# A change to a kernel

A Trainium2 kernel in raw Bass. Each change is traced through the code before it is run; then its result is given, and at the end why.

## The inputs

From the reference program:

~~~python
D_MODEL = 2048
BATCH = 1
SEQ = 256
DEPTH = 1
N_BRANCH = 4
BRANCH_W = D_MODEL // N_BRANCH
NSA_HEADS = 8
NSA_KV_GROUPS = 2
NSA_HEAD_DIM = BRANCH_W // NSA_HEADS
CMP_LEN = 32
CMP_STRIDE = 16
SLC_BLOCK = 64
SLC_TOP_N = 16
WIN = 512
Q_BLOCK = 128
S5_GROUP = 16
S5_GROUPS = BRANCH_W // S5_GROUP
S5_STATE = 64
POOL_WINDOWS = (2, 4, 8, 16)
POOL_GROUPS = len(POOL_WINDOWS)
POOL_GROUP = BRANCH_W // POOL_GROUPS
RET_HEADS = 4
RET_HEAD_DIM = BRANCH_W // RET_HEADS
RET_CHUNK = 128
D_FF = 4 * D_MODEL
PLE_DIM = 256
NORM_EPS = 1e-6
NEG_INF = -1e30
FORCE_BONUS = 1e4
NSA_Q_COLS = NSA_HEADS * NSA_HEAD_DIM
NSA_KV_COLS = 6 * NSA_KV_GROUPS * NSA_HEAD_DIM
NSA_GATE_COLS = 3 * NSA_HEADS
SPLIT_SIZES = (NSA_Q_COLS, NSA_KV_COLS, NSA_GATE_COLS, BRANCH_W, BRANCH_W,
               BRANCH_W, BRANCH_W, BRANCH_W, BRANCH_W, N_BRANCH * D_MODEL)
IN_COLS = sum(SPLIT_SIZES)
kernel_name = "hybrid_nsa_s5_pool_retention_block"
~~~

The reference program's inputs, by name, type and shape:

~~~text
x: float32 [1, 256, 2048]
p: float32 [1, 1, 256, 256]
g_mix: float32 [1, 2048]
w_in: float32 [1, 2048, 12568]
w_cmp_k: float32 [1, 32, 64, 64]
w_cmp_v: float32 [1, 32, 64, 64]
s5_a_re: float32 [1, 32, 64]
s5_a_im: float32 [1, 32, 64]
s5_log_dt: float32 [1, 32]
s5_b_re: float32 [1, 32, 64, 16]
s5_b_im: float32 [1, 32, 64, 16]
s5_c_re: float32 [1, 32, 16, 64]
s5_c_im: float32 [1, 32, 16, 64]
s5_d: float32 [1, 512]
s5_w_glu: float32 [1, 512, 1024]
pool_w: float32 [1, 4, 128, 128]
pool_scale: float32 [1, 512]
w_branch: float32 [1, 4, 512, 2048]
w_out: float32 [1, 2048, 2048]
g_mlp: float32 [1, 2048]
w_mlp_up: float32 [1, 2048, 8192]
w_mlp_down: float32 [1, 8192, 2048]
w_ple_gate: float32 [1, 2048, 2048]
w_ple_proj: float32 [1, 256, 2048]
g_final: float32 [2048]
~~~

## The kernel

This version passes the check below. Parts that the changes do not touch are left out, as marked.

~~~python
import math
from contextlib import ExitStack
import numpy as np
import concourse.bass as bass
from concourse import mybir
F32 = mybir.dt.float32
F32R = mybir.dt.float32r
ALU = mybir.AluOpType
ACT = mybir.ActivationFunctionType
AX_X = mybir.AxisListType.X
P = 128
D = 2048
S = 256
TT = S // P
KT = D // P
CW = 512
TK = 2
NCH = D // CW
TPU = KT // TK
BW = D // 4
NH, NG, DH = 8, 2, 64
R = NH // NG
NCMP = (S - 32) // 16 + 1
CP = 32
RH, RD = 4, 128
SG, SN, SC = 32, 64, 16
ST = SG * SN // P
TH = P
EPS = 1e-6
NEG = -1e30
FF = 4 * D
NFG = FF // D
PD = 256
KV0 = 0
Q0 = KV0 + 6 * NG * DH
NG0 = Q0 + NH * DH
S50 = NG0 + 3 * NH
PL0 = S50 + BW
RQ0 = PL0 + BW
RK0 = RQ0 + BW
RV0 = RK0 + BW
RG0 = RV0 + BW
ZS = RG0 + BW
NZ = -(-ZS // CW)
ZLAST = ZS - (NZ - 1) * CW
U_MG = NZ
U_GP = U_MG + 4 * NCH
U_BR = U_GP + 1
U_WO = U_BR + NCH
U_FF = U_WO + NCH
U_PG = U_FF + NFG * 2 * NCH
U_END = U_PG + NCH
TILES = U_END * TPU
T_MG = U_MG * TPU
G_MG = NZ
G_GP = G_MG + 4 * NCH
G_BR = G_GP + 2 + NCH
G_WO = G_BR + 4 * NCH
G_FF = G_WO + NCH
G_PG = G_FF + NFG * 2 * NCH
TP_RET, TP_GLU, TP_M = 0, 1, 2
TP_H = TP_M + NCH
TP_FF = TP_H + NCH
TP_P = TP_FF + NFG * NCH
X_LOADS = [(0, TPU - 1), (1, 1)]
X_SQUARES = [(0, TPU - 1), (1, 2)]
X_SCALED = 4
RING = 4
AHEAD = RING - 1
WARM = 2
LOADED = 7
A_BAND, A_POOL, A_SEL, A_QTR, A_KTR, A_CS, A_PCT = 2, 4, 6, 7, 8, 9, 13
A_HEAD = [14 + 4 * i for i in range(NH)]
A_TURN = [A_KTR, A_HEAD[1] + 3, A_HEAD[4] + 3]
A_MOVE = [A_KTR + 1 + i for i in range(4)]
HEAD_MOVES = {2: (1, 0), 3: (1, 2), 5: (2, 0), 6: (2, 2)}
A_RTR = A_HEAD[-1] + 5
A_RS = [A_RTR + 2 + i for i in range(RH)]
A_U5 = A_RS[-1] + 1
A_RQUAD = A_U5 + 2
A_S5 = [A_RQUAD + 2 + 8 * n for n in range(8)]
A_END = 4 * NCH * TPU
LEAD, BETWEEN = TPU - 2, 2
ENTRY = [(0, j) for j in range(LEAD)] + [(1, j) for j in range(BETWEEN)]\
    + [(0, j) for j in range(LEAD, TPU)] + [(1, j) for j in range(BETWEEN, TPU)]
def place(n, j):
    return ENTRY[n * TPU + j] if n < 2 else (n, j)
def lag(n):
    return BETWEEN - 1 if n == 1 else 0
def lag_mlp(n, first):
    return (lag(n) if first else 0) if n < NCH else lag(n - NCH)
def place_mlp(n, j, first):
    if n < NCH:
        return place(n, j) if first else (n, j)
    m, kj = place(n - NCH, j)
    return NCH + m, kj
def hybrid_layer(nc, a, out):
    ctx = ExitStack()
    with ctx:
        offset = [-(-nc.sbuf_base // 32) * 32]
        names = [0]
        def at(off, shape, dt=F32):
            names[0] += 1
            return nc.alloc_sbuf_tensor_at(f"sb{names[0]}", [P, *shape], dt, offset=off).ap()
        def size(shape):
            return 4 * int(np.prod(shape))
        class Region:
            def __init__(self, off, nbytes):
                self.off, self.end = off, off + nbytes
            def __call__(self, *shape, dt=F32):
                off, self.off = self.off, -(-(self.off + size(shape)) // 32) * 32
                assert self.off <= self.end, (self.off, self.end)
                return at(off, shape, dt)
        def region(nbytes):
            off = offset[0]
            offset[0] += nbytes
            return off, nbytes
        KB = 1024
        always = Region(*region(54 * KB))
        ra = region(32 * KB)
        rb = region(32 * KB)
        rc = region(ZS * 2 * 4)
        rd = region(nc.sbuf_top - offset[0] - 32)
        raw = always(RING, TK * CW)
        whi = always(RING, TK * CW, dt=F32R)
        wlo = always(RING, TK * CW, dt=F32R)
        ident = always(P)
        g_mix = always(KT)
        g_mlp = always(KT)
        s5_d = always(4)
        rstd = always(3, TT)
        ssq = always(3, TT)
        ssq_last = always(TT, NCH + 1)
        p_raw = always(TK, S)
        s5p = always(3, ST)
        small = always(40, ST)
        r = Region(*ra)
        u_hi, u_lo = r(KT, S, dt=F32R), r(KT, S, dt=F32R)
        r = Region(*ra)
        v_hi, v_lo = r(KT, S, dt=F32R), r(KT, S, dt=F32R)
# ... lines 141 to 222 left out
        acc = [ctx.enter_context(nc.psum_tensor(f"ps{i}", [P, 2 * CW], F32)) for i in range(2)]
        side = ctx.enter_context(nc.psum_tensor("ps2", [P, 4 * CW], F32))
        aux = [side[:, 2 * i * CW:2 * (i + 1) * CW] for i in range(2)]
        def sem(name):
            return ctx.enter_context(nc.semaphore(name))
# ... lines 228 to 280 left out
        sg = {n: sem(n) for n in (
            "pool_band pool_copied pool_mixed pool_hi pool_lo "
            "cmp_tr cmp_copied cmp_sum cmp_sb xg_zero xg_sum xg_sb q_tr q_sb k_tr k_sb "
            "ngate_done cs_done cs_sub cs_exp pc_done pc_tr pc_sb "
            "sc_done sc_max sc_exp sc_scaled pt_tr pt_sb pv_done nsa_hi nsa_lo "
            "rot_done lane_done moved rs_done rs_dec ry_done ry_ssq ry_var ry_std rgate_done ret_done "
            "s5_dt s5_arg s5_exp s5_th s5_sin bu_done bu_used sh_done c_done y5_done y5_gelu y5_hi y5_lo "
            "sq_done merged_done").split()}
        C = CW
        HC = C // 2
        def cols(w, r0, c0, width=C):
            rows = slice(r0, r0 + TK * P) if isinstance(r0, int) else bass.ds(r0, TK * P)
            cs = slice(c0, c0 + width) if isinstance(c0, int) else bass.ds(c0, width)
            return w[rows, cs].rearrange("(k p) n -> p k n", p=P)
        def load_tile(sp, u, j, src, width=C):
            if not isinstance(u, int) or u * TPU + j >= RING:
                sp.wait_ge(lo_done, u * TPU + (j - RING + 1))
            s = j % RING
            sp.dma_start(raw[:, s, :].rearrange("p (k n) -> p k n", k=TK)[:, :, 0:width], src)\
                .then_inc(raw_in[s], 16)
        def split_hi(act, u, j):
            if isinstance(u, int) and u * TPU + j >= TILES:
                return
            act.wait_ge(raw_in[j % RING], u * (16 * TPU // RING) + 16 * (j // RING + 1))
            if not isinstance(u, int) or u * TPU + j >= RING:
                act.wait_ge(tile_used, u * TPU + (j - RING + 1))
            act.activation(whi[:, j % RING, :], raw[:, j % RING, :], ACT.Copy).then_inc(hi_done, 1)
        def split_lo(eng, u, j):
            if isinstance(u, int) and u * TPU + j >= TILES:
                return
            eng.wait_ge(hi_done, u * TPU + (j + 1))
            eng.tensor_tensor(wlo[:, j % RING, :], raw[:, j % RING, :], whi[:, j % RING, :].bitcast(F32),
                              ALU.subtract).then_inc(lo_done, 1)
# ... lines 314 to 318 left out
            s = j % RING
            for k in range(TK):
                w_h = whi[:, s, k * C:k * C + width]
                w_l = wlo[:, s, k * C:k * C + width]
                for tt in range(TT):
                    o = acc[par][:, tt * C:tt * C + width]
                    xh = x_hi[:, kt + k, tt * P:(tt + 1) * P]
                    xl = x_lo[:, kt + k, tt * P:(tt + 1) * P]
                    pe.matmul(o, xh, w_h, start=first and k == 0, stop=False)
                    pe.matmul(o, xh, w_l, start=False, stop=False)
                    mm = pe.matmul(o, xl, w_h, start=False, stop=last and k == TK - 1)
            mm.then_inc(tile_used, 1)
        def group_ready(eng, u, j):
            eng.wait_ge(tile_used, u * TPU + (j + 1))
        def quad_in(pe, n, par, src):
            if not isinstance(n, int) or n >= 2:
                pe.wait_ge(tp_lo, n - 1)
            for k in range(4):
                for tt in range(TT):
                    mm = pe.transpose(aux[par][:, k * S + tt * P:k * S + (tt + 1) * P], src(k, tt), ident[:, :])
            mm.then_inc(tp_in, 1)
        def quad_hi(act, n, par, dst, scale=None):
            act.wait_ge(tp_in, n + 1)
            if scale is None:
                act.activation(dst.rearrange("p k t -> p (k t)"), aux[par][:, :], ACT.Copy).then_inc(tp_hi, 1)
                return
            for k in range(4):
                i = act.activation(dst[:, k, :], aux[par][:, k * S:(k + 1) * S], ACT.Copy, scale=scale[:, k:k + 1])
            i.then_inc(tp_hi, 1)
        def quad_lo(v, n, par, dst, hi, scale=None):
            v.wait_ge(tp_hi, n + 1)
            if scale is None:
                v.tensor_tensor(dst.rearrange("p k t -> p (k t)"), aux[par][:, :],
                                hi.rearrange("p k t -> p (k t)").bitcast(F32), ALU.subtract).then_inc(tp_lo, 1)
                return
            for k in range(4):
                i = v.scalar_tensor_tensor(out=dst[:, k, :], in0=aux[par][:, k * S:(k + 1) * S],
                                           scalar=scale[:, k:k + 1], in1=hi[:, k, :].bitcast(F32),
                                           op0=ALU.mult, op1=ALU.subtract)
            i.then_inc(tp_lo, 1)
        def strips(v, par, src):
            for tt in range(TT):
                dst = aux[1 - par][:, :].rearrange("p (r t k n) -> p t k r n", r=4, t=TT, k=4)[:, tt]
                ins = v.transpose(dst, src(tt).rearrange("p (k r m) -> p k r m", k=4, r=4))
            ins.then_inc(strips_done, 1)
        def blocks(act, n, par, lo, hi):
            if lo == 0:
                act.wait_ge(strips_done, n + (1 - TP_GLU))
            for i in range(lo, hi):
                q, r = i // 4, i % 4
                dst = aux[par][32 * r:32 * r + 32, :].rearrange("p (k t m) -> p t k m", k=4, t=TT)[:, :, :, 32 * q:32 * q + 32]
                src = aux[1 - par][32 * q:32 * q + 32, r * S:(r + 1) * S].rearrange("p (t k m) -> p t k m", t=TT, k=4)
                ins = act.activation(dst, src, ACT.Copy)
            if hi == 16:
                ins.then_inc(tp_in, 1)
        turned_cols = [S50, RQ0, RK0]
        def turn_cols(v, n):
            if n:
                v.wait_ge(sg["moved"], n)
            for tt in range(TT):
                dst = lane[:].rearrange("p (r t k n) -> p t k r n", r=4, t=TT, k=4)[:, tt]
                c0 = turned_cols[n]
                ins = v.transpose(dst, z[:, tt, c0:c0 + BW].rearrange("p (k r m) -> p k r m", k=4, r=4))
            ins.then_inc(sg["lane_done"], 1)
        def move_cols(act, n, part):
            if part == 0:
                act.wait_ge(sg["lane_done"], n + 1)
            c0 = turned_cols[n]
            for i in range(4 * part, 4 * part + 4):
                q, r = i // 4, i % 4
                dst = z[32 * r:32 * r + 32, :, c0:c0 + BW].rearrange("p t (k m) -> p t k m", k=4)[:, :, :, 32 * q:32 * q + 32]
                src = lane[32 * q:32 * q + 32, r * S:(r + 1) * S].rearrange("p (t k m) -> p t k m", t=TT, k=4)
                ins = act.activation(dst, src, ACT.Copy)
            if part == 3:
                ins.then_inc(sg["moved"], 1)
        def turned_part(n, k, tt):
            return z[:, tt, turned_cols[n] + k * P:turned_cols[n] + (k + 1) * P]
        def turned_both(n, k):
            return z[:, :, turned_cols[n] + k * P:turned_cols[n] + (k + 1) * P]
        def features(x, tt, k):
            return x[:, tt, k * P:(k + 1) * P]
        def interleaved(step):
            at_tile = [0]
            def until(n):
                while at_tile[0] < min(n, A_END):
                    step(at_tile[0])
                    at_tile[0] += 1
            return until
        gate_mem = nc.dram_tensor("gate_mem", (4 * NCH, P, TT * CW), F32, kind="Internal").ap()
        block = ctx.enter_context(nc.Block())
        @block.sync
        def _(sp):
            def first_tile(j):
                if j >= RING:
                    sp.wait_ge(lo_done, j - RING + 1)
                for k in range(TK):
                    row = (j * TK + k) * P
                    sp.dma_start(raw[:, j % RING, k * C:(k + 1) * C], a["w_mix"][row:row + P, 0:C])\
                        .then_inc((raw_in if k else first_in)[j % RING], 16)
            for i in range(NZ):
                width = C if i < NZ - 1 else ZLAST
                for j in range(TPU):
                    if i == 0:
                        sp.dma_start(xt[:, TK * j:TK * (j + 1), :], cols(a["xt"], j * TK * P, 0, S))\
                            .then_inc(xt_in[j], 16)
                        first_tile(j)
                    else:
                        load_tile(sp, i, j, cols(a["w_mix"], j * TK * P, i * C, width), width)
                    if (i, j) in X_LOADS:
                        tt = X_LOADS.index((i, j))
                        sp.dma_start(xin[:, tt, :], a["x"][tt * P:(tt + 1) * P, :]).then_inc(x_in[tt], 16)
                if i == 1:
                    sp.dma_start(s5p[:, :, :], a["s5p"]).then_inc(const_in, 16)
                    sp.dma_start(ident[:, :], a["ident"]).then_inc(const_in, 16)
                    sp.dma_start(g_mlp[:, :], a["g_mlp"]).then_inc(const_in, 16)
                    sp.dma_start(s5_d[:, :], a["s5_d"]).then_inc(const_in, 16)
                    sp.dma_start(p_raw[:, :, :], a["pt"].rearrange("(k p) t -> p k t", p=P)).then_inc(p_in, 16)
                if i == 3:
                    sp.wait_ge(x_lo, TPU)
                    sp.wait_ge(ssq_done, TT)
                    sp.dma_start(w_cmp[:, :, :], a["w_cmp"]).then_inc(cmp_in, 16)
                    sp.dma_start(cmp_sel[:, :, :], a["cmp_sel"]).then_inc(cmp_in, 16)
                    sp.dma_start(pool_s[:, :], a["pool_scale"]).then_inc(pool_in, 16)
                if i == 4:
                    sp.dma_start(band[:, :, :, :], a["band"]).then_inc(pool_in, 16)
                if i == 5:
                    sp.dma_start(w_pool[:, :, :], a["w_pool"].rearrange("g c d -> c g d")).then_inc(pool_in, 16)
            def gate_tile(t):
                i, j = t // TPU, t % TPU
                load_tile(sp, U_MG + i, j, cols(a["w_in"], j * TK * P, ZS + (i % 4) * D + (i // 4) * C))
                if j == LOADED and i:
                    gate_store(i - 1)
            def gate_store(i):
                sp.wait_ge(grp_free, 2 * (G_MG + i + 1))
                sp.dma_start(gate_mem[i], gstage[:, i % 2, :]).then_inc(gate_out[i % 2], 16)
            until = interleaved(gate_tile)
            until(A_QTR + LOADED)
            sp.wait_ge(sg["pool_lo"], 1)
            sp.wait_ge(sg["cmp_sum"], 1)
# ... lines 458 to 466 left out
            for j in range(TPU):
                if j < 4:
                    src = cols(a["w_glu"], (j % 2) * TK * P, (1 - j // 2) * C)
                else:
                    src = cols(a["w_pp"], 0, (j - 4) * C)
                load_tile(sp, U_GP, j, src)
            gate_store(4 * NCH - 1)
            def gate_load(n, b):
                sp.dma_start(gates[:, b, :], gate_mem[4 * n + b]).then_inc(gate_in[b], 16)
# ... lines 476 to 494 left out
            def mlp_loads(g, first):
                for n in range(2 * NCH):
                    for j in range(TPU):
                        m, kj = place_mlp(n, j, first)
                        src = cols(a["w_up"], kj * TK * P, g * D + m * C) if n < NCH else\
                            cols(a["w_down"], g * D + kj * TK * P, (m - NCH) * C)
                        load_tile(sp, g * (2 * NCH) + (U_FF + n), j, src)
            mlp_loads(0, True)
            with sp.Fori(1, NFG) as g:
# ... lines 504 to 509 left out
            def store(tt, c0, c1):
                sp.dma_start(out[tt * P:(tt + 1) * P, c0:c1], h[:, tt, c0:c1]).then_inc(out_sem, 16)
# ... lines 512 to 520 left out
        def _(pe):
# ... lines 522 to 549 left out
            def gate_tile(t):
                i, j = t // TPU, t % TPU
                products(pe, U_MG + i, j, G_MG + i, (G_MG + i) % 2, u_hi, u_lo, j * TK, j == 0, j == TPU - 1)
# ... lines 553 to 591 left out
            def q_pairs(c0, o):
                for tt in range(TT):
                    mm = pe.transpose(o[:, tt * P:(tt + 1) * P], z[:, tt, c0:c0 + P], ident[:, :])
                return mm
            def q_block(hd, half):
                return hd // 2 if half == hd % 2 else NH // 2 + (hd + 1) // 2
            until(A_QTR)
            pe.wait_ge(sg["pool_lo"], 1)
            for k in range(4):
                mm = q_pairs(Q0 + k * P, aux[0][:, k * S:(k + 1) * S])
            mm.then_inc(sg["q_tr"], 1)
            until(A_KTR)
            for g in range(NG):
                for tt in range(TT):
# ... lines 606 to 611 left out
            for k in range(4):
                mm = q_pairs(Q0 + k * P - DH, aux[0][:, k * S:(k + 1) * S])
            mm.then_inc(sg["q_tr"], 1)
            def cmp_scores(rr):
                for g in range(NG):
                    for tt in range(TT):
                        o = tt * C + (g * R + rr) * CP
                        mm = pe.matmul(aux[1][:, o:o + CP],
                                       q_t[tt * DH:(tt + 1) * DH, q_block(2 * rr + g, tt), tt * P:(tt + 1) * P],
                                       kc_t[tt * DH:(tt + 1) * DH, g, :], start=True, stop=True)
                return mm
            def scores(hd):
                if hd >= 1:
                    pe.wait_ge(sg["sc_exp"], 4 * hd)
                for tt in (1, 0):
                    n = (tt + 1) * P
                    for i in range(2):
                        o = i * C + (0 if tt else S)
                        mm = pe.matmul(aux[0][:, o:o + n],
                                       q_t[i * DH:(i + 1) * DH, q_block(hd, i), tt * P:(tt + 1) * P],
                                       k_t[i * DH:(i + 1) * DH, hd % 2, 0:n], start=True, stop=True)
                mm.then_inc(sg["sc_done"], 1)
# ... lines 634 to 648 left out
            for hd in range(NH):
                until(A_HEAD[hd] + 3)
                pe.wait_ge(sg["sc_scaled"], hd + 1)
                if hd == 0:
# ... lines 653 to 656 left out
                for n, (i, b) in enumerate(blocks):
                    src = prob[:, hd % 2, :]
                    s0 = 4 * P + i * P if b == 0 else i * 2 * P + (b - 1) * P
                    o = aux[1][:, n * P:(n + 1) * P] if n < 4 else aux[0][:, (n - 4) * C + 3 * P:(n - 3) * C]
                    mm = pe.transpose(o, src[:, s0:s0 + P], ident[:, :])
                mm.then_inc(sg["pt_tr"], 1)
                until(A_HEAD[hd] + 4)
                pe.wait_ge(sg["pt_sb"], 2 * hd + 2)
                if hd + 1 < NH:
# ... lines 666 to 682 left out
            def ret_scores(hd):
                if hd >= 2:
                    pe.wait_ge(sg["rs_dec"], hd - 1)
                b = (hd % 2) * C
                pe.matmul(aux[0][:, b:b + S].rearrange("p (t n) -> p t n", t=TT), turned_part(2, hd, 0),
                          turned_both(1, hd), start=True, stop=True)
                pe.matmul(aux[0][:, b + S:b + 3 * P], turned_part(2, hd, 1), turned_part(1, hd, 1),
                          start=True, stop=True).then_inc(sg["rs_done"], 1)
            until(A_RS[0])
            pe.wait_ge(sg["moved"], 3)
            pe.wait_ge(sg["nsa_lo"], 2)
            ret_scores(0)
# ... lines 695 to 712 left out
            def s5_inputs(n):
                q, hf = n // TT, n % TT
                for im in range(2):
                    for i in range(4):
                        o = i * C + im * P
                        mm = pe.matmul(side[:, o:o + P], s5_b[32 * i:32 * i + 32, q, im, :],
                                       turned_part(0, q, hf)[32 * i:32 * i + 32, :], start=True, stop=True)
                mm.then_inc(sg["bu_done"], 1)
            def s5_outputs(n):
                q, hf = n // TT, n % TT
                if n == 0:
                    pe.wait_ge(s5_in, 16)
                pe.wait_ge(sg["sh_done"], n + 1)
                for i in range(4):
                    o = aux[1][32 * i:32 * i + 32, (q % 2) * C + 2 * P + hf * P:(q % 2) * C + 3 * P + hf * P]
                    pe.matmul(o, s5_c[:, 0, 4 * q + i, :], vr[:, n % 2, i, :], start=True, stop=False)
                    mm = pe.matmul(o, s5_c[:, 1, 4 * q + i, :], vi[:, n % 2, i, :], start=False, stop=True)
                mm.then_inc(sg["c_done"], 1)
# ... lines 731 to 765 left out
            def mlp_group(g, first, final):
                for n in range(2 * NCH):
                    up = n < NCH
                    for j in range(TPU):
                        m, kj = place_mlp(n, j, first)
                        if first and m == 0 and kj in (0, TPU - 2):
                            pe.wait_ge(tp_lo, TP_H + (NCH if kj else NCH - 1))
                        if m == NCH and kj in (0, TPU - 2):
                            pe.wait_ge(tp_lo, g * NCH + (TP_FF + (NCH if kj else NCH - 1)))
                        products(pe, g * (2 * NCH) + (U_FF + n), j, g * (2 * NCH) + (G_FF + m), (G_FF + m) % 2,
                                 v_hi if up else f_hi, v_lo if up else f_lo, kj * TK, kj == 0, kj == TPU - 1)
# ... lines 777 to 803 left out
        def _(act):
            act.dma_start(g_mix[:, :], a["g_mix"]).then_inc(g_in, 16)
            act.wait_ge(zeros_done, 1)
            act.activation(rstd[:, 0, 0:1], z[:, 0, 0:1], ACT.Copy)
            act.wait_ge(g_in, 16)
            def first_split(j):
                for k in range(TK):
                    act.wait_ge((raw_in if k else first_in)[j % RING], 16 * (j // RING + 1))
                    if j >= RING and k == 0:
                        act.wait_ge(tile_used, j - RING + 1)
                    act.activation(whi[:, j % RING, k * C:(k + 1) * C], raw[:, j % RING, k * C:(k + 1) * C], ACT.Copy)\
                        .then_inc(hi_done if k else first_hi, 1)
            def x_high(j):
                act.wait_ge(xt_in[j], 16)
                for k in range(TK * j, TK * (j + 1)):
                    i = act.activation(u_hi[:, k, :], xt[:, k, :], ACT.Copy, scale=g_mix[:, k:k + 1])
                i.then_inc(x_hi, 1)
            def leave(i):
                group_ready(act, i, TPU - 1)
                width = C if i < NZ - 1 else ZLAST
                act.activation(z[:, 0, i * C:i * C + width], acc[i % 2][:, 0:width], ACT.Copy,
                               scale=rstd[:, 0, 0:1]).then_inc(grp_free, 1)
            for j in range(TPU):
                x_high(j)
                first_split(j)
            for i in range(NZ):
                for j in range(TPU):
                    if (i, j) in X_SQUARES:
                        tt = X_SQUARES.index((i, j))
                        act.wait_ge(x_in[tt], 16)
                        act.activation(xsq[:, tt, :], xin[:, tt, :], ACT.Square, accum_out=ssq[:, 0, tt:tt + 1])\
                            .then_inc(ssq_done, 1)
                    if (i, j) == (1, X_SCALED):
                        act.wait_ge(var_done, 1)
                        act.activation(rstd[:, 0, :], ssq[:, 0, :], ACT.Sqrt).then_inc(std_done, 1)
                        act.wait_ge(rstd_done, 1)
                        leave(0)
                    if i or j + AHEAD >= TPU:
                        split_hi(act, i, j + AHEAD)
                if i:
                    leave(i)
                if i == 2:
                    act.wait_ge(const_in, 64)
                    act.activation(small[:, 0, :], s5p[:, 2, :], ACT.Exp).then_inc(sg["s5_dt"], 1)
                if i == 3:
                    act.wait_ge(sg["s5_arg"], 1)
                    act.activation(small[:, 2, :], small[:, 1, :], ACT.Exp).then_inc(sg["s5_exp"], 1)
                if i == 4:
                    act.wait_ge(sg["s5_th"], 1)
                    act.activation(small[:, 8, :], small[:, 6, :], ACT.Sin).then_inc(sg["s5_sin"], 1)
                    act.activation(small[:, 9, :], small[:, 7, :], ACT.Sin).then_inc(sg["s5_sin"], 1)
            def gate_tile(t):
                i, j = t // TPU, t % TPU
                split_hi(act, U_MG + i, j + AHEAD)
                if j == TPU - 1:
                    group_ready(act, U_MG + i, j)
                    if i >= 2:
                        act.wait_ge(gate_out[i % 2], 16 * (i // 2))
                    for tt in range(TT):
                        act.activation(gstage[:, i % 2, tt * C:(tt + 1) * C],
                                       acc[(G_MG + i) % 2][:, tt * C:(tt + 1) * C],
                                       ACT.Sigmoid, scale=rstd[:, 0, tt:tt + 1]).then_inc(grp_free, 1)
            until = interleaved(gate_tile)
            until(A_BAND)
            act.wait_ge(sg["pool_band"], 1)
            act.activation(pool_t[:, :, :].rearrange("p g t -> p (g t)"), aux[0][:, :], ACT.Copy)\
                .then_inc(sg["pool_copied"], 1)
            until(A_POOL)
            act.wait_ge(sg["pool_mixed"], 1)
            for g in range(4):
                act.activation(o_hi[:, 8 + g, :], aux[0][:, g * S:(g + 1) * S], ACT.Copy, scale=pool_s[:, g:g + 1])\
                    .then_inc(sg["pool_hi"], 1)
            def q_heads(half):
                act.wait_ge(sg["q_tr"], half + 1)
                if half:
                    act.activation(q_t[:, NH, :], aux[1][:, S:2 * S], ACT.Copy, scale=DH ** -0.5)
                act.activation(q_t[:, 4 * half:4 * half + 4, :].rearrange("p k t -> p (k t)"), aux[0][:, :], ACT.Copy,
                               scale=DH ** -0.5).then_inc(sg["q_sb"], 1)
            until(A_QTR)
            q_heads(0)
            until(A_KTR)
            act.wait_ge(sg["k_tr"], 1)
            act.activation(k_t[:, :, :].rearrange("p k t -> p (k t)"), aux[1][:, C:2 * C], ACT.Copy).then_inc(sg["k_sb"], 1)
            q_heads(1)
            act.activation(ngate[:, :, :], z[:, :, NG0:NG0 + 3 * NH], ACT.Sigmoid).then_inc(sg["ngate_done"], 1)
            for part in range(2):
                until(A_MOVE[part])
                move_cols(act, 0, part)
            until(A_CS + 2)
            act.wait_ge(sg["cs_sub"], 1)
            act.activation(pc[:, :, :, :].rearrange("p t h n -> p (t h n)"),
                           pc[:, :, :, :].rearrange("p t h n -> p (t h n)"), ACT.Exp).then_inc(sg["cs_exp"], 1)
            for part in range(2, 4):
                until(A_MOVE[part])
                move_cols(act, 0, part)
            for hd in range(NH):
                turn, part = HEAD_MOVES.get(hd, (0, 0))
                if turn:
                    until(A_HEAD[hd])
                    move_cols(act, turn, part)
                until(A_HEAD[hd] + 1)
                act.wait_ge(sg["sc_max"], hd + 1)
                if hd >= 2:
                    act.wait_ge(sg["pt_tr"], hd - 1)
                for n, (o, w) in enumerate(((0, S), (S, S), (C, P), (C + P, P))):
                    src = n % 2 * C + n // 2 * S
                    act.activation(prob[:, hd % 2, o:o + w], aux[0][:, src:src + w], ACT.Exp, bias=stat[:, hd, n:n + 1],
                                   accum_out=stat[:, hd, 4 + n:5 + n]).then_inc(sg["sc_exp"], 1)
                if turn:
                    until(A_HEAD[hd] + 2)
                    move_cols(act, turn, part + 1)
                until(A_HEAD[hd] + 3)
                act.wait_ge(sg["pt_tr"], hd + 1)
                if hd >= 2:
                    act.wait_ge(sg["pv_done"], hd // 2)
                act.activation(prob_t[:, hd % 2, 0:C], aux[1][:, 0:C], ACT.Copy).then_inc(sg["pt_sb"], 1)
                act.activation(prob_t[:, hd % 2, C:6 * P].rearrange("p (i k) -> p i k", i=2),
                               aux[0][:, :].rearrange("p (i k) -> p i k", i=2)[:, :, 3 * P:4 * P], ACT.Copy)\
                    .then_inc(sg["pt_sb"], 1)
                if hd % 4 == 3:
                    until(A_HEAD[hd] + 4)
                    act.wait_ge(sg["pv_done"], hd // 2 + 1)
                    k = hd // 4 * 2
                    act.activation(o_hi[:, k:k + 2, :].rearrange("p k t -> p (k t)"), aux[1][:, C:2 * C], ACT.Copy)\
                        .then_inc(sg["nsa_hi"], 1)
                    act.wait_ge(sg["nsa_lo"], hd // 4 + 1)
            until(A_RTR)
            act.activation(rgate[:, :, :], z[:, :, RG0:RG0 + BW], ACT.Silu).then_inc(sg["rgate_done"], 1)
            for hd in range(RH):
                until(A_RS[hd] + 1)
                act.wait_ge(sg["ry_done"], hd + 1)
                for tt in range(TT):
                    if hd or tt:
                        act.wait_ge(sg["ry_ssq"], hd * TT + tt)
                    act.activation(rjunk[:, :], aux[1][:, tt * C + hd * P:tt * C + (hd + 1) * P], ACT.Square,
                                   accum_out=rstat[:, 0, tt * RH + hd:tt * RH + hd + 1]).then_inc(sg["ry_ssq"], 1)
            act.wait_ge(sg["ry_var"], 1)
            act.activation(rstat[:, 1, :], rstat[:, 0, :], ACT.Sqrt).then_inc(sg["ry_std"], 1)
            until(A_RQUAD)
            act.wait_ge(sg["ret_done"], 1)
            quad_hi(act, TP_RET, 1, o_hi[:, 12:16, :])
            for q in range(4):
                until(A_S5[2 * q + 2] + 6 if q < 3 else A_S5[7] + 10)
                act.wait_ge(sg["y5_done"], q + 1)
                act.activation(y5[:, :], y5[:, :], ACT.Gelu_apprx_tanh).then_inc(sg["y5_gelu"], 1)
                act.wait_ge(sg["y5_gelu"], q + 1)
                act.activation(y_hi[:, q, :], y5[:, :], ACT.Copy).then_inc(sg["y5_hi"], 1)
            act.wait_ge(p_in, 16)
            act.wait_ge(sg["bu_done"], 4 * TT)
            act.activation(p_hi[:, :, :], p_raw[:, :, :], ACT.Copy).then_inc(pt_hi, 1)
            until(A_END)
            def turned(t, n, par):
                if 1 <= t <= 3:
                    blocks(act, n, par, (0, 5, 10)[t - 1], (5, 10, 16)[t - 1])
            for j in range(TPU):
                split_hi(act, U_GP, j + AHEAD)
                if j == 1:
                    group_ready(act, U_GP, 1)
                    act.activation(glu_s, acc[G_GP % 2][:, :], ACT.Sigmoid).then_inc(grp_free, 2)
                turned(j - 3, TP_GLU, 1)
            quad_hi(act, TP_GLU, 1, o_hi[:, 4:8, :])
            def merged_hi(n):
                quad_hi(act, TP_M + n, n % 2, m_hi[:, 4 * n:4 * n + 4, :])
            def hidden_hi(k):
                quad_hi(act, TP_H + k, (TP_H + k) % 2, v_hi[:, 4 * k:4 * k + 4, :], g_mlp[:, 4 * k:4 * k + 4])
            def last_hi(k):
                quad_hi(act, TP_P + k, (TP_P + k) % 2, v_hi[:, 4 * k:4 * k + 4, :])
            for n in range(NCH):
                for j in range(TPU):
                    split_hi(act, U_BR + n, j + AHEAD)
                    if n:
                        turned(j, TP_M + n - 1, (n - 1) % 2)
                    if j == 4 and n:
                        merged_hi(n - 1)
            for n in range(NCH):
# ... lines 979 to 1007 left out
                            turned(t, TP_P + n - NCH - 1, (TP_P + n - NCH - 1) % 2)
                        if t == 4 and 1 <= n <= NCH:
                            quad_hi(act, g * NCH + (TP_FF + n - 1), (TP_FF + n - 1) % 2, f_hi[:, 4 * n - 4:4 * n, :])
                        if first and n == 0 and t == 4:
                            hidden_hi(NCH - 1)
                            for tt in range(TT):
                                if tt:
                                    act.wait_ge(ssq_done, TT + tt)
                                act.activation(junk[:, :], h[:, tt, :], ACT.Square, accum_out=ssq[:, 1, tt:tt + 1])\
                                    .then_inc(ssq_done, 1)
                        if first and n == 0 and j == TPU - 1:
                            act.wait_ge(var_done, 2)
                            act.activation(rstd[:, 1, :], ssq[:, 1, :], ACT.Sqrt).then_inc(std_done, 1)
                            act.wait_ge(rstd_done, 2)
                        if final and t == 4 and n > NCH:
                            last_hi(n - NCH - 1)
            mlp_group(0, True, False)
            with act.Fori(1, NFG - 1) as g:
                mlp_group(g, False, False)
            mlp_group(NFG - 1, False, True)
            def last_squares(n):
                for tt in range(TT):
                    act.wait_ge(h_done, TT * n + tt + 1)
                    act.activation(pp[:, tt, n * C:(n + 1) * C], h[:, tt, n * C:(n + 1) * C], ACT.Square,
                                   accum_out=ssq_last[:, tt, n:n + 1]).then_inc(last_ssq, 1)
            for n in range(NCH):
                for j in range(TPU):
                    split_hi(act, U_PG + n, j + AHEAD)
                    m, kj = place(n, j)
                    if m < NCH - 1 and kj == TPU - 1:
                        group_ready(act, U_PG + n, j)
                        for tt in range(TT):
                            act.activation(pgate[:, m, tt * C:(tt + 1) * C], acc[(G_PG + m) % 2][:, tt * C:(tt + 1) * C],
                                           ACT.Sigmoid).then_inc(grp_free, 1)
                    if n == 0:
                        turned(j, TP_P + NCH - 1, (TP_P + NCH - 1) % 2)
                    if n == 0 and j == 4:
                        last_hi(NCH - 1)
                    if n and j == 4:
                        last_squares(n - 1)
            for tt in range(TT):
                act.wait_ge(half_summed, tt + 1)
                for i in range(2):
                    c0 = tt * C + i * HC
                    act.activation(pgate[:, NCH - 1, c0:c0 + HC], acc[(G_PG + NCH - 1) % 2][:, c0:c0 + HC],
                                   ACT.Sigmoid).then_inc(half_gated, 1)
                act.activation(pgate[:, tt, 0:1], rstd[:, 1, 0:1], ACT.Sqrt)
                for i in range(2):
                    c0 = (NCH - 1) * C + i * HC
                    act.wait_ge(half_added, 2 * tt + i + 1)
                    act.activation(pp[:, tt, c0:c0 + HC], h[:, tt, c0:c0 + HC], ACT.Square,
                                   accum_out=ssq_last[:, tt, NCH - 1 + i:NCH + i]).then_inc(half_ssq, 1)
                act.wait_ge(half_var, tt + 1)
                act.activation(rstd[:, 2, tt:tt + 1], ssq[:, 2, tt:tt + 1], ACT.Sqrt).then_inc(half_std, 1)
                if tt == 0:
                    act.activation(pgate[:, 2, 0:1], rstd[:, 1, 0:1], ACT.Sigmoid)
            act.wait_ge(half_rstd, TT)
            act.wait_ge(half_weighted, TT)
            for n in range(2, NCH):
                hc = h[:, 1, n * C:(n + 1) * C]
                act.activation(hc, hc, ACT.Copy, scale=rstd[:, 2, 1:2]).then_inc(out_act, 1)
        @block.gpsimd
        def _(gp):
            gp.memset(z[:, 0, 0:C], 0.0).then_inc(zeros_done, 1)
        @block.vector
        def _(v):
            done = [0]
            def link(ins):
                done[0] += 1
                ins.then_inc(dve, 1)
                v.wait_ge(dve, done[0])
            def mean_square(n):
                v.wait_ge(ssq_done, TT * (n + 1))
                v.tensor_scalar(ssq[:, n, :], ssq[:, n, :], 1.0 / D, EPS, ALU.mult, ALU.add).then_inc(var_done, 1)
            def inverse(n):
                v.wait_ge(std_done, n + 1)
                v.reciprocal(rstd[:, n, :], rstd[:, n, :]).then_inc(rstd_done, 1)
            sm = lambda i: small[:, i, :]
            def s5_angles():
                v.wait_ge(sg["s5_dt"], 1)
                v.tensor_tensor(sm(1), s5p[:, 0, :], sm(0), ALU.mult).then_inc(sg["s5_arg"], 1)
                link(v.tensor_tensor(sm(3), s5p[:, 1, :], sm(0), ALU.mult))
                magic = 1.5 * 2.0 ** 23
                link(v.tensor_scalar(sm(4), sm(3), 1.0 / (2 * math.pi), magic, ALU.mult, ALU.add))
                link(v.tensor_scalar(sm(4), sm(4), -magic, None, ALU.add))
                p1 = 6.28125
                p2 = math.floor((2 * math.pi - p1) * 2 ** 20) / 2 ** 20
                p3 = 2 * math.pi - p1 - p2
                src = 3
                for part in (p1, p2, p3):
                    link(v.scalar_tensor_tensor(out=sm(5), in0=sm(4), scalar=-part, in1=sm(src), op0=ALU.mult, op1=ALU.add))
                    src = 5
                top = float(np.nextafter(np.float32(math.pi), np.float32(0)))
                link(v.tensor_scalar(sm(6), sm(5), top, -top, ALU.min, ALU.max))
                link(v.tensor_scalar(sm(7), sm(6), -1.0, None, ALU.mult))
                link(v.tensor_tensor(sm(7), sm(6), sm(7), ALU.max))
                v.tensor_scalar(sm(7), sm(7), -1.0, math.pi / 2, ALU.mult, ALU.add).then_inc(sg["s5_th"], 1)
            def s5_numerator():
                v.wait_ge(sg["s5_sin"], 2)
                v.wait_ge(sg["s5_exp"], 1)
                link(v.tensor_tensor(sm(10), sm(2), sm(9), ALU.mult))
                link(v.tensor_scalar(sm(10), sm(10), -1.0, None, ALU.add))
                link(v.tensor_tensor(sm(11), sm(2), sm(8), ALU.mult))
                link(v.tensor_tensor(sm(12), s5p[:, 0, :], s5p[:, 0, :], ALU.mult))
                link(v.tensor_tensor(sm(13), s5p[:, 1, :], s5p[:, 1, :], ALU.mult))
                link(v.tensor_tensor(sm(14), sm(12), sm(13), ALU.add))
                link(v.reciprocal(sm(14), sm(14)))
            def s5_coefficients():
                link(v.tensor_tensor(sm(12), sm(10), s5p[:, 0, :], ALU.mult))
                link(v.tensor_tensor(sm(13), sm(11), s5p[:, 1, :], ALU.mult))
                link(v.tensor_tensor(sm(12), sm(12), sm(13), ALU.add))
                link(v.tensor_tensor(sm(15), sm(12), sm(14), ALU.mult))
                link(v.tensor_tensor(sm(12), sm(11), s5p[:, 0, :], ALU.mult))
                link(v.tensor_tensor(sm(13), sm(10), s5p[:, 1, :], ALU.mult))
                link(v.tensor_tensor(sm(12), sm(12), sm(13), ALU.subtract))
                link(v.tensor_tensor(sm(16), sm(12), sm(14), ALU.mult))
                link(v.tensor_copy(sm(20), sm(9)))
                link(v.tensor_copy(sm(21), sm(8)))
            def s5_power(k):
                c0, s0, c1, s1 = (20 + 2 * k + i for i in range(4))
                link(v.tensor_tensor(sm(12), sm(c0), sm(c0), ALU.mult))
                link(v.tensor_tensor(sm(13), sm(s0), sm(s0), ALU.mult))
                link(v.tensor_tensor(sm(c1), sm(12), sm(13), ALU.subtract))
                link(v.tensor_tensor(sm(12), sm(c0), sm(s0), ALU.mult))
                link(v.tensor_scalar(sm(s1), sm(12), 2.0, None, ALU.mult))
            def s5_double(half, k, parts=("cos", "sin")):
                c, s_ = rot_c[half], rot_s[half]
                n = 2 ** k
                pw = lambda i: small[:, i, 8 * half:8 * half + 8].rearrange("p (h i o) -> p h i o", h=2, o=1)\
# ... lines 1137 to 1150 left out
            def leave(i):
                group_ready(v, i, TPU - 1)
                width = C if i < NZ - 1 else ZLAST
                v.tensor_scalar(z[:, 1, i * C:i * C + width], acc[i % 2][:, C:C + width], rstd[:, 0, 1:2], None,
                                ALU.mult).then_inc(grp_free, 1)
            for j in range(TPU):
# ... lines 1157 to 1161 left out
                for k in range(TK):
                    v.wait_ge(hi_done if k else first_hi, j + 1)
                    part = slice(k * C, (k + 1) * C)
                    v.tensor_tensor(wlo[:, j % RING, part], raw[:, j % RING, part], whi[:, j % RING, part].bitcast(F32),
                                    ALU.subtract).then_inc(lo_done if k else first_lo, 1)
            for i in range(NZ):
# ... lines 1168 to 1192 left out
            def gate_tile(t):
                split_lo(v, U_MG + t // TPU, t % TPU + AHEAD)
# ... lines 1195 to 1219 left out
            v.tensor_copy(kc_t[:, :, :].rearrange("p g n -> p (g n)"), aux[1][:, P:P + NG * CP]).then_inc(sg["xg_sb"], 1)
# ... lines 1221 to 1227 left out
            def bc_mask(which, tt):
                return cmask[:, which, tt:tt + 1, :].to_broadcast([P, NH, CP])
# ... lines 1230 to 1256 left out
            def rotate(i):
                c0, tt = (RQ0, RK0)[i // 2], i % 2
                x = z[:, tt, c0:c0 + BW]
                heads = x.rearrange("p (h d) -> p h d", h=RH)
                sw = x.rearrange("p (h i two) -> p h i two", h=RH, two=2)[:, :, :, ::-1]
                cs = rot[:, 0, tt:tt + 1, :].to_broadcast([P, RH, P])
                sn = rot[:, 1, tt:tt + 1, :].to_broadcast([P, RH, P])
                link(v.tensor_tensor(rtmp[:, :].rearrange("p (h i two) -> p h i two", h=RH, two=2), sw,
                                     sn.rearrange("p h (i two) -> p h i two", two=2), ALU.mult))
                link(v.tensor_tensor(heads, heads, cs, ALU.mult))
                v.tensor_tensor(x, x, rtmp[:, :], ALU.add).then_inc(sg["rot_done"], 1)
            for hd in range(NH):
                until(A_HEAD[hd])
                v.wait_ge(sg["sc_done"], hd + 1)
                both = aux[0][:, :].rearrange("p (i k) -> p i k", i=2)
# ... lines 1272 to 1277 left out
                v.tensor_reduce(stat[:, hd, 2:4], s0, AX_X, ALU.max, negate=True).then_inc(sg["sc_max"], 1)
                until(A_HEAD[hd] + 1)
                v.wait_ge(sg["sc_exp"], 4 * hd + 4)
                link(v.reciprocal(stat[:, hd, 8:12], stat[:, hd, 4:8]))
# ... lines 1282 to 1287 left out
                i.then_inc(sg["sc_scaled"], 1)
                until(A_HEAD[hd] + 2)
                if hd < 4:
                    if hd == 0:
# ... lines 1292 to 1299 left out
                if hd >= 4:
                    k = 2 * (hd - 4)
                    if k < 6:
                        s5_double(1, k)
                    until(A_HEAD[hd] + 3)
                    if k < 6:
                        s5_double(1, k + 1)
# ... lines 1307 to 1310 left out
                if hd % 4 == 3:
                    k = hd // 4 * 2
                    until(A_HEAD[hd] + 4)
                    v.wait_ge(sg["nsa_hi"], hd // 4 + 1)
                    v.tensor_tensor(o_lo[:, k:k + 2, :].rearrange("p k t -> p (k t)"), aux[1][:, C:2 * C],
# ... lines 1316 to 1344 left out
            def s5_sum(q):
                v.wait_ge(sg["c_done"], 2 * q + 2)
                if q < 3:
                    v.wait_ge(sg["bu_done"], 2 * q + 4)
                if q:
                    v.wait_ge(sg["y5_lo"], q)
                halves = lambda x: x.rearrange("p (t n) -> p t n", t=TT)
                v.scalar_tensor_tensor(out=halves(y5[:, :]), in0=turned_both(0, q), scalar=s5_d[:, q:q + 1],
                                       in1=halves(aux[1][:, (q % 2) * C + S:(q % 2) * C + 2 * S]), op0=ALU.mult, op1=ALU.add)\
                    .then_inc(sg["y5_done"], 1)
            def s5_low(q):
                v.wait_ge(sg["y5_hi"], q + 1)
                v.tensor_tensor(y_lo[:, q, :], y5[:, :], y_hi[:, q, :].bitcast(F32), ALU.subtract)\
                    .then_inc(sg["y5_lo"], 1)
# ... lines 1359 to 1370 left out
            for n in range(4 * TT):
# ... lines 1372 to 1390 left out
                for i in range(4):
                    r_ = small[:, 2, 4 * q + i:4 * q + i + 1].to_broadcast([P, TH])
                    for src, dst, st in ((vr_, sr, 34), (vi_, si, 35)):
                        init = 0.0 if hf == 0 else small[:, st, i:i + 1]
                        link(v.tensor_tensor_scan(dst[:, i, :], r_, src[:, i, :], init, ALU.mult, ALU.add))
                    if i == 1:
                        until(A_S5[n] + 4)
# ... lines 1398 to 1446 left out
            def merged_lo(n):
                quad_lo(v, TP_M + n, n % 2, m_lo[:, 4 * n:4 * n + 4, :], m_hi[:, 4 * n:4 * n + 4, :])
            def hidden_lo(k):
                quad_lo(v, TP_H + k, (TP_H + k) % 2, v_lo[:, 4 * k:4 * k + 4, :], v_hi[:, 4 * k:4 * k + 4, :],
                        g_mlp[:, 4 * k:4 * k + 4])
            def last_lo(k):
                quad_lo(v, TP_P + k, (TP_P + k) % 2, v_lo[:, 4 * k:4 * k + 4, :], v_hi[:, 4 * k:4 * k + 4, :])
# ... lines 1454 to 1477 left out
            def turn_h(k, tp):
                strips(v, (tp + k) % 2, lambda tt: h[:, tt, k * C:(k + 1) * C])
            def add_residual(n, par):
                hc = h[:, :, n * C:(n + 1) * C]
                v.tensor_tensor(hc, acc[par][:, :].rearrange("p (t n) -> p t n", t=TT), hc, ALU.add)\
                    .then_inc(grp_free, 2)
# ... lines 1484 to 1540 left out
            def add_gated(n):
                for tt in range(TT):
                    v.wait_ge(grp_free, 2 * (G_PG + n) + tt + 1)
                    ga = pgate[:, n, tt * C:(tt + 1) * C]
                    hc = h[:, tt, n * C:(n + 1) * C]
                    link(v.tensor_tensor(ga, ga, pp[:, tt, n * C:(n + 1) * C], ALU.mult))
                    v.tensor_tensor(hc, hc, ga, ALU.add).then_inc(h_done, 1)
            def weigh(n):
                for tt in range(TT):
                    v.wait_ge(last_ssq, TT * n + tt + 1)
                    hc = h[:, tt, n * C:(n + 1) * C]
                    v.tensor_tensor(hc, hc, g_fin[:, n * C:(n + 1) * C], ALU.mult).then_inc(h_weighted, 1)
# ... lines 1553 to 1590 left out
def band_matrix():
    t = np.arange(S)
    out = np.zeros((S, 4, S), np.float32)
    for g, w in enumerate((2, 4, 8, 16)):
        inside = (t[None, :] >= t[:, None]) & (t[None, :] < t[:, None] + w)
        out[:, g] = inside / np.minimum(t + 1, w)[None, :] - (t[None, :] == t[:, None])
    return np.ascontiguousarray(out.reshape(TT, P, 4, S).transpose(1, 2, 0, 3))
def rotation():
    angle = np.repeat(1.0 / 10000.0 ** np.linspace(0.0, 1.0, RD // 2), 2)
    angle = np.arange(S)[:, None] * angle[None, :]
    sign = np.where(np.arange(RD) % 2 == 0, -1.0, 1.0)
    both = np.stack([np.cos(angle), np.sin(angle) * sign]).reshape(2, TT, P, RD)
    return np.ascontiguousarray(both.transpose(2, 0, 1, 3).astype(np.float32))
def decays():
    gamma = 1.0 - 2.0 ** (-5.0 - np.arange(RH))
    rel = np.arange(S)[None, :] - np.arange(P)[:, None]
    d = np.where(rel >= 0, gamma[:, None, None] ** np.maximum(rel, 0), 0.0) * RD ** -0.5
    d = np.concatenate([d, d[:, :, :P]], axis=2)
    return np.ascontiguousarray(d.transpose(1, 0, 2).astype(np.float32))
def compressed_mask():
    t, n = np.arange(S)[:, None], np.arange(CP)[None, :]
    seen = (n < NCMP) & (16 * n + 31 <= t)
    both = np.stack([np.where(seen, 0.0, NEG), seen.astype(np.float64)]).reshape(2, TT, P, CP)
    return np.ascontiguousarray(both.transpose(2, 0, 1, 3).astype(np.float32))
def block_sums():
    sel = np.zeros((4, NG, 16, NG, 2, R, CP), np.float32)
    for g in range(NG):
        for half in range(2):
            for n in range(NCMP):
                sel[:, g, n + half, g, half, :, n] = 1.0
    return np.ascontiguousarray(sel.reshape(P, 2 * NG, P))
def kernel(x, p, g_mix, w_in, w_cmp_k, w_cmp_v, s5_a_re, s5_a_im, s5_log_dt, s5_b_re, s5_b_im,
# ... lines 1623 to 1628 left out
    def by_partition(v):
        return np.ascontiguousarray(np.asarray(v).reshape(-1, P).T)
    def states(v):
        return np.asarray(v)[0].reshape(ST, P).T
# ... lines 1633 to 1667 left out
    aps = {k[3:]: nc.dram_tensor(k, v.shape, mybir.dt.from_np(v.dtype), kind="ExternalInput").ap()
           for k, v in arrays.items()}
    out = nc.dram_tensor("out", (S, D), F32, kind="ExternalOutput").ap()
# ... lines 1671 to 1674 left out
~~~

## The check

Each version is built for the chip and then run in the instruction-level simulator with its race detector on. The run must end, and the outputs must be finite and agree with the reference within bounds. A version can fail by a data race, a semaphore race, a deadlock, NaN or inf, wrong values, a read of memory that it has not written, or a refusal by the build. The simulator fills memory that was never written with NaN and refuses most reads of bytes that still belong to an earlier tile.

## Change 1, to the kernel above

~~~diff
--- before.py
+++ after.py
@@ -72,8 +72,6 @@
 A_BAND, A_POOL, A_SEL, A_QTR, A_KTR, A_CS, A_PCT = 2, 4, 6, 7, 8, 9, 13
 A_HEAD = [14 + 4 * i for i in range(NH)]
 A_TURN = [A_KTR, A_HEAD[1] + 3, A_HEAD[4] + 3]
-A_MOVE = [A_KTR + 1 + i for i in range(4)]
-HEAD_MOVES = {2: (1, 0), 3: (1, 2), 5: (2, 0), 6: (2, 2)}
 A_RTR = A_HEAD[-1] + 5
 A_RS = [A_RTR + 2 + i for i in range(RH)]
 A_U5 = A_RS[-1] + 1
@@ -380,17 +378,15 @@
                 c0 = turned_cols[n]
                 ins = v.transpose(dst, z[:, tt, c0:c0 + BW].rearrange("p (k r m) -> p k r m", k=4, r=4))
             ins.then_inc(sg["lane_done"], 1)
-        def move_cols(act, n, part):
-            if part == 0:
-                act.wait_ge(sg["lane_done"], n + 1)
+        def move_cols(gp, n):
+            gp.wait_ge(sg["lane_done"], n + 1)
             c0 = turned_cols[n]
-            for i in range(4 * part, 4 * part + 4):
+            for i in range(16):
                 q, r = i // 4, i % 4
                 dst = z[32 * r:32 * r + 32, :, c0:c0 + BW].rearrange("p t (k m) -> p t k m", k=4)[:, :, :, 32 * q:32 * q + 32]
                 src = lane[32 * q:32 * q + 32, r * S:(r + 1) * S].rearrange("p (t k m) -> p t k m", t=TT, k=4)
-                ins = act.activation(dst, src, ACT.Copy)
-            if part == 3:
-                ins.then_inc(sg["moved"], 1)
+                ins = gp.tensor_copy(dst, src)
+            ins.then_inc(sg["moved"], 1)
         def turned_part(n, k, tt):
             return z[:, tt, turned_cols[n] + k * P:turned_cols[n] + (k + 1) * P]
         def turned_both(n, k):
@@ -886,21 +882,11 @@
             act.activation(k_t[:, :, :].rearrange("p k t -> p (k t)"), aux[1][:, C:2 * C], ACT.Copy).then_inc(sg["k_sb"], 1)
             q_heads(1)
             act.activation(ngate[:, :, :], z[:, :, NG0:NG0 + 3 * NH], ACT.Sigmoid).then_inc(sg["ngate_done"], 1)
-            for part in range(2):
-                until(A_MOVE[part])
-                move_cols(act, 0, part)
             until(A_CS + 2)
             act.wait_ge(sg["cs_sub"], 1)
             act.activation(pc[:, :, :, :].rearrange("p t h n -> p (t h n)"),
                            pc[:, :, :, :].rearrange("p t h n -> p (t h n)"), ACT.Exp).then_inc(sg["cs_exp"], 1)
-            for part in range(2, 4):
-                until(A_MOVE[part])
-                move_cols(act, 0, part)
             for hd in range(NH):
-                turn, part = HEAD_MOVES.get(hd, (0, 0))
-                if turn:
-                    until(A_HEAD[hd])
-                    move_cols(act, turn, part)
                 until(A_HEAD[hd] + 1)
                 act.wait_ge(sg["sc_max"], hd + 1)
                 if hd >= 2:
@@ -909,9 +895,6 @@
                     src = n % 2 * C + n // 2 * S
                     act.activation(prob[:, hd % 2, o:o + w], aux[0][:, src:src + w], ACT.Exp, bias=stat[:, hd, n:n + 1],
                                    accum_out=stat[:, hd, 4 + n:5 + n]).then_inc(sg["sc_exp"], 1)
-                if turn:
-                    until(A_HEAD[hd] + 2)
-                    move_cols(act, turn, part + 1)
                 until(A_HEAD[hd] + 3)
                 act.wait_ge(sg["pt_tr"], hd + 1)
                 if hd >= 2:
@@ -1069,6 +1052,8 @@
         @block.gpsimd
         def _(gp):
             gp.memset(z[:, 0, 0:C], 0.0).then_inc(zeros_done, 1)
+            for n in range(3):
+                move_cols(gp, n)
         @block.vector
         def _(v):
             done = [0]
~~~

### Trace

1. Hunks in diff order.
   - Constants: `A_MOVE` and `HEAD_MOVES` go.
   - `move_cols`: it becomes one call of 16 `gp.tensor_copy` from `lane` into `z` at columns `c0:c0+BW`, and the last copy increments `moved`. The wait on `lane_done` stays.
   - Scalar stream: the calls for turns 0, 1 and 2 go, with the `until` calls that placed them.
   - GpSimd stream: after the memset, `for n in range(3): move_cols(gp, n)`.

2. Names. Are the two deleted constants still used? `A_TURN` names `A_KTR`, `A_HEAD[1] + 3` and `A_HEAD[4] + 3`, and neither deleted name. In the printed text both were read only in the removed scalar lines. The parameter `gp` replaces `act`, and the new caller passes the GpSimd engine.

3. Operand legality, memory. The Trainium skill's PSUM page says GpSimd cannot touch PSUM, so where does `lane` live? `acc` is two tensors of 1024 fp32, that is 2 × 2 banks. `side` is 2048 fp32, that is 4 banks. Together they fill all 8 banks, and `aux` is a view of `side`. `lane` is 4*S = 1024 fp32 wide and is named apart from these. During the heads `aux[0]` and `aux[1]` hold scores, transposes and sums, so `lane` could not share them over the same time, and `acc` holds the gate products. Its definition is left out, but it must be SBUF. `z` is SBUF too: the passing GpSimd block memsets it.

4. Operand legality, shape. For i = 0: q = 0, r = 0, source `lane[0:32, 0:256]` as (t 2, k 4, m 32), destination `z[0:32, :, c0:c0+512]` as (t 2, k 4, columns 0:32 of each 128). For i = 6: q = 1, r = 2, source partitions 32..63, columns 512:768, destination partitions 64..95, columns 32:64 of each 128. For i = 15: source partitions 96..127, columns 768:1024, destination partitions 96..127, columns 96:128. Each is a partition dim plus three free dims of 2 × 4 × 32, fp32 on both sides, so no cast. Starts are 0, 32, 64 or 96. Source and destination quadrants differ for 12 of the 16 copies, as in the old scalar copies. The skill says core k owns partitions [16k, 16k+15] for ordinary compute; it does not say that a copy with shifted output partitions is refused. This stays a small doubt. Plain fp32 copies give the same values.

5. Do all 16 copies cover what the old parts covered? The old parts ran i = 0..3, 4..7, 8..11, 12..15; the new loop runs 0..15. The 16 (q, r) pairs fill 4 partition bands by 4 column bands, each once, so the destinations are disjoint.

6. Is one increment on the sixteenth copy enough? The skill's GpSimd page warns that consecutive Pool instructions are not a barrier between cores: a copy reading partitions that a different core wrote in the preceding one can be stale. Here every copy reads `lane` and writes `z`; none reads an earlier copy's output. Per the same page each core takes an instruction after finishing its share of the one before, and an instruction completes only when all eight cores are done, idle cores included. Completion of i = 15 therefore implies copies 0..14 landed.

7. Semaphore values. `turn_cols(0)` has no `moved` wait and sets `lane_done` to 1. GpSimd waits for 1, copies, `moved` = 1. `turn_cols(1)` waits for `moved` 1, overwrites `lane`, `lane_done` = 2; GpSimd waits for 2, `moved` = 2. `turn_cols(2)` waits for 2, `lane_done` = 3, then `moved` = 3. The tensor engine's `pe.wait_ge(sg["moved"], 3)` is met. Each semaphore has one incrementing engine in the printed lines, and no clear appears.

8. Can the new queue hang? GpSimd depends only on `lane_done`. Vector turns at `A_HEAD[1] + 3` and `A_HEAD[4] + 3` depend on the previous move. Nothing GpSimd waits for depends on its own later work. The removed scalar waits on `lane_done` only shorten what the scalar stream blocks on.

9. Is the new writer of `z` ordered after the old writers and readers? Scalar `leave` writes `z[:, 0, ...]`. Vector reads that half in `v.transpose`, so it must already have an order with scalar, and `lane_done` carries it to GpSimd. Vector wrote half 1 itself. `rotate` changes RQ0 and RK0 columns on the vector queue before their turn. The transposes reading these columns precede the `lane_done` increment. Other printed readers use different columns: `q_pairs` at Q0, `ngate` at NG0 (24 columns, ending where S50 starts), `rgate` at RG0. `q_pairs(Q0 - DH)` reaches below Q0, not S50. A faster move 0 thus meets no other reader of S50.

10. Readers after the move. `ret_scores(0)` follows the `moved` wait for 3; `s5_inputs` follows on the same queue. `s5_sum` reads `turned_both(0, q)` on vector after `c_done`, and vector already waited for `moved` 1 and 2 in its turns. These close.

11. Does losing scalar program order expose `lane`? Formerly scalar read `lane`; now GpSimd does, so later scalar writes into bytes sharing its place need an order after GpSimd's reads. `prob`, `prob_t`, `stat` and `q_t` are live alongside `lane` in heads 2..6, and `o_hi` is written both before and after, so these do not share its bytes. `rjunk` and `rstat` follow `ry_done`, which comes from PE after `moved` 3. `y5`, `y_hi` and `p_hi` follow PE work after it too. `rgate` is different: at `A_RTR` scalar writes it with no printed wait that covers move 2. `until(A_RTR)` waits on tiles that PE uses before its `moved` wait at `A_RS[0]`. Only an overlap of `rgate` with `lane` makes this a race.

12. The allocations in lines 141 to 222 are left out, as are the loads in 458 to 466, which could wait on a scalar signal issued after the old last move. No printed line shows an overlap of `lane` with either, so neither is charged.

13. Neighbouring instructions. The GpSimd copies share an SBUF port pair with vector; the skill describes blocking there, not corruption. The memset of `z[:, 0, 0:C]` precedes them by the `lane_done` chain and covers KV0 columns 0:512 only, below S50. Sections left out (`s5_double`, `mlp_group`, `products`, `first_products`, `kernel`) do not carry the move.

14. Weighing. No printed line gives a certain fault. The riskiest new access is GpSimd's write of `z` and read of `lane`, closed by `gp.wait_ge(sg["lane_done"], n + 1)` on one side and by `v.wait_ge(sg["moved"], n)` and `pe.wait_ge(sg["moved"], 3)` on the other. A data race through hidden reuse of `lane` ranks next, then a refusal of the shifted partitions. The expectation is a pass.

Verdict before the run: it passes the check (chance of passing: 73 in 100).

### Result

The version failed with a data race.

~~~text
RaceCondition: Single-core race (core 0)
WRITE(sb22_70) without proper synchronization with prior op READ(sb22_70) which is PE instruction #1015, but this WRITE is only synchronized with PE instructions through #998.
Prior Instruction I-2695 :  PE Matmult wait:S[xg_sb]>=1 out=[dt.float32@ps2_set+1280:[[2048, 128], [1, 128]]] in=[dt.float32@sb4_52_set:[[128, 128], [1, 128]], dt.float32@sb22_70_set+1216:[[8752, 128], [1, 128]]] start_tensor_calc=True stop_tensor_calc=True is_transpose=True tile_size=(128, 128) tile_position=(0, 0) 
Current Instruction I-11369 :  PL TensorCopy wait:S[lane_done]>=1 out=[dt.float32@sb22_70_set+1304:[[8752, 32], [4376, 2], [128, 4], [1, 32]]] in=[dt.float32@sb63_111_set:[[1024, 32], [1, 256]]] 
~~~

## Trying a fix

The message sets an earlier PE transpose read of `z` (`sb22_70`) at +1216, 128 columns wide, against GpSimd's first copy, which writes at +1304. Q0 is 768, NG0 1280 and S50 1304, so 1216 is `Q0 + 4 * P - DH`. The read spans 1216..1343 and takes in the first 40 S50 columns. Its output, `ps2` +1280, is `aux[1][:, S:]`, which `q_heads(1)` reads into `q_t[:, NH, :]`. The transpose is likely in lines 606 to 611, before the second `q_tr` increment. Scalar formerly waited for `q_tr` 2 in `q_heads(1)` before move 0; change 1's call on GpSimd waits only for `lane_done`, which Vector sets. Step 9 missed this reader. GpSimd needs that `q_tr` wait before its loop. Moves 1 and 2 write from 2328 on, outside this read, and follow the same wait.

~~~diff
--- before.py
+++ after.py
@@ -1053,4 +1053,5 @@
         def _(gp):
             gp.memset(z[:, 0, 0:C], 0.0).then_inc(zeros_done, 1)
+            gp.wait_ge(sg["q_tr"], 2)
             for n in range(3):
                 move_cols(gp, n)
~~~

`q_tr` reaches 2 with the last transpose of that group on PE, and matmuls complete in program order, so the read at +1216 is finished before any GpSimd copy writes. Nothing printed on PE before that increment needs `moved`, so no wait cycle appears. The remaining risk is a second ordering that scalar once gave, likely a reuse of `lane` in the left-out allocations, for instance by `rgate`. A pass is more likely than not. Chance of passing: 79 in 100.

The patched version passed the check.

The run confirms the fault and the cure: with `gp.wait_ge(sg["q_tr"], 2)` the write follows the read, and the patched version was not run on a chip. The copies stay on GpSimd. The code line of the transpose is left out: the pass bears out that it stands before the second `q_tr` increment, while its place in lines 606 to 611 stays a guess. The doubt about `rgate` and `lane` brought no report. The passing run named no other fault.

## Why change 1 failed

An overwrite must be ordered after the earlier read: the check demands it. `q_heads(1)` gave that order through scalar's program order.

On a chip the access is equally unordered (the Trainium skill calls that a hazard). The disputed columns, however, land in partitions 88..127 of q block 8, and the printed `scores` and `cmp_scores` read that block only at partitions 0..63, for head 7. Output damage is therefore unlikely: likely checker only, not run.

The trace in hindsight. Step 9 went wrong: "`q_pairs(Q0 - DH)` reaches below Q0, not S50." It checked the low end of the shifted pairs and assumed four of them, so its conclusion that a faster move 0 "meets no other reader of S50" is false too. The printed loop does end at column 1215, and the transpose at 1216 itself is not printed. Its existence was still visible: scalar copies `aux[1][:, S:2 * S]` into `q_t[:, NH, :]`, and `q_block(7, 0)` gives 4 + 4 = 8. That ninth block of `q_t` is the fifth of the shifted series, so its start and its width P follow from the four that are printed.

Step 8 is right that, for a hang, the removed scalar waits "only shorten" what scalar blocks on. Step 11 asked what losing scalar order exposes for `lane` but not for `z`. The question for `z` leads to `q_heads(1)`, which stands shortly before the removed first move in scalar's stream. Step 14's claim that the write of `z` is "closed by" the `lane_done` and `moved` waits is therefore false: neither orders it after the transpose, and `q_tr` is missing.

To carry over. When copies move from one engine's stream to another, list the waits that stood before them in the old stream and find which earlier reads and writes of the bytes that the copies write, and which earlier writes of the bytes that they read, those waits covered. Each of these still needs an order in the new stream, for instance from a wait there or from one that reaches it through another engine. Work out the full column span of such accesses, including tiles that run past their own section.
